# A change to a kernel

A Trainium2 kernel in Tile. Each change is traced through the code before it is run; then its result is given, and at the end why.

## The inputs

From the reference program:

~~~python
D_MODEL = 1024
BATCH = 1
SEQ = 512
DEPTH = 1
HEAD_DIM = 64
W_BR = D_MODEL // 2
N_BRANCH = 3
H_A = W_BR // HEAD_DIM
MOBA_BLOCK = 256
MOBA_TOPK = 3
MOBA_QCHUNK = 32
DIL_PAIRS = ((128, 1), (512, 4), (2048, 16))
N_DIL = len(DIL_PAIRS)
H_B = W_BR // HEAD_DIM
DIL_QCHUNK = 64
H_C = W_BR // HEAD_DIM
KV_C = 2
SWA_WINDOW = 128
N_BUCKETS = 32
REL_MAX_DIST = 2048
H_TOT = H_A + N_DIL * H_B + H_C
OFF_A = 0
OFF_B = H_A
OFF_C = H_A + N_DIL * H_B
EPS = 1e-6
NEG_INF = -1e30
SPLIT_SIZES = ([W_BR] * 4
               + [N_DIL * W_BR] * 3 + [W_BR]
               + [W_BR, KV_C * HEAD_DIM, KV_C * HEAD_DIM, W_BR]
               + [N_BRANCH * D_MODEL])
C_IN = int(sum(SPLIT_SIZES))
SPLIT_POINTS = [int(v) for v in np.cumsum(SPLIT_SIZES)[:-1]]
kernel_name = "hybrid_moba_dilated_swa_gated_trunk"
_drawn_inputs = setup_inputs
def setup_inputs(seed: int = 0) -> dict:
    key = jax.random.key(seed)
    ks = jax.random.split(key, 8)
    x = jax.random.normal(ks[0], (BATCH, SEQ, D_MODEL), jnp.float32)
    ln_g = 1.0 + 0.02 * jax.random.normal(ks[1], (DEPTH, D_MODEL), jnp.float32)
    w_in = jax.random.normal(ks[2], (DEPTH, D_MODEL, C_IN), jnp.float32) * D_MODEL ** -0.5
    qk_g = 1.0 + 0.02 * jax.random.normal(ks[3], (DEPTH, 6, HEAD_DIM), jnp.float32)
    sinks = 0.5 * jax.random.normal(ks[4], (DEPTH, H_C), jnp.float32)
    w_branch = jax.random.normal(ks[5], (DEPTH, N_BRANCH, W_BR, D_MODEL), jnp.float32) * W_BR ** -0.5
    w_out = jax.random.normal(ks[6], (DEPTH, D_MODEL, D_MODEL), jnp.float32) * D_MODEL ** -0.5
    rel_bias = 0.2 * jax.random.normal(ks[7], (H_TOT, N_BUCKETS), jnp.float32)
    return {"x": x, "ln_g": ln_g, "w_in": w_in, "qk_g": qk_g, "sinks": sinks,
            "w_branch": w_branch, "w_out": w_out, "rel_bias": rel_bias}
def setup_inputs(seed=0):
    import zlib
    import numpy as np
    out = dict(_drawn_inputs(seed))
    spreads = {}
    factors = {'ln_g': 8.0, 'qk_g': 8.0, 'sinks': 200.0, 'rel_bias': 3.859}
    for name, (base, spread) in spreads.items():
        noise = np.random.default_rng([zlib.crc32(name.encode()), seed]).standard_normal(out[name].shape)
        drawn = base * np.exp(spread * noise) if base else spread * noise
        out[name] = __import__('jax').numpy.asarray(drawn.astype(out[name].dtype))
    for name, factor in factors.items():
        out[name] = (out[name] * factor).astype(out[name].dtype)
    return out
~~~

## The kernel

This version passes the check below.

~~~python
import math
from contextlib import ExitStack
import numpy as np
import concourse.bass as bass
import concourse.tile as tile
from concourse import mybir
F32 = mybir.dt.float32
F32R = mybir.dt.float32r
AF = mybir.ActivationFunctionType
ALU = mybir.AluOpType
AX = mybir.AxisListType
PSUM = bass.MemoryType.PSUM
DRAM = bass.MemoryType.DRAM
S = 512
D = 1024
NT = 4
KT = 8
BIG = 1e30
EPS = 1e-6
WBUFS = 6
LBUFS = 4
KEEP = 2
UNITS = ("A0", "W0", "R0", "Z0", "A1", "W1", "R1", "Z1", "C0", "C1")
SPILL = [(k, h) for k in "ABC" for h in range(2) if UNITS.index(("Z" if k == "B" else k) + str(h)) < len(UNITS) - KEEP]
ORDER = "BAC"
LOEVERY = 4
RATION = {"A0": (48, 0.5), "W0": (48, 0.5), "W1": (48, 0.5), "C0": (8, 0.6), "C1": (0, 0.9)}
KINDS = ("A", "W", "C", "R", "Z")
SPAN = {
    "A": (640, 511, 1, 511),
    "W": (384, 255, 1, 128),
    "C": (384, 255, 1, 127),
    "R": (256, 127, 4, 508),
    "Z": (256, 127, 4, 508),
}
OFF = {}
_o = 0
for _k in KINDS:
    OFF[_k] = _o
    _o += SPAN[_k][0]
NOFF = _o
HEAD0 = {"A": 0, "W": 8, "R": 16, "Z": 24, "C": 32}
QA, KA, VA, GA = 0, 512, 1024, 1536
QB, KB, VB, GB = 2048, 3584, 5120, 6656
QC, KC, VC, GC = 7168, 7680, 7808, 7936
GL = 8448
def shape_constants():
    n_b, max_d = 32, 2048
    half = n_b // 2
    oh = np.zeros((32, NOFF), np.float32)
    mk = np.zeros((8, NOFF), np.float32)
    for k in KINDS:
        n, d0, step, dmax = SPAN[k]
        dist = (d0 - np.arange(n)) * step
        ok = (dist >= 0) & (dist <= dmax)
        if k == "Z":
            ok &= dist % 16 == 0
        dd = np.maximum(dist, 0)
        ratio = np.log(np.maximum(dd, 1).astype(np.float32) / np.float32(half)) / np.float32(
            math.log(max_d / half)
        )
        large = np.minimum(half + (ratio * np.float32(n_b - half)).astype(np.int32), n_b - 1)
        bucket = np.where(dd < half, dd, large)
        cols = OFF[k] + np.arange(n)
        oh[bucket[ok], cols[ok]] = -1.0
        mk[:, cols[~ok]] = BIG
    ident = np.zeros((128, 256), np.float32)
    ident[np.arange(128), np.arange(128)] = 1.0
    ident[np.arange(128), 255 - np.arange(128)] = 1.0
    em = np.zeros((128, 512), np.float32)
    for g in range(4):
        for h in range(8):
            em[32 * g + h, h * 64 : (h + 1) * 64] = 1.0
    oh = np.concatenate([oh, oh])
    return {"c_ident": ident, "c_onehot": oh, "c_mask": mk, "c_expand": em}
def perm_view(v, perm):
    if perm == "R":
        return v.rearrange("p (i r) -> p r i", r=4)
    return v.rearrange("p (t i) -> p t i", i=128)
def body(tc, x, ln_g, w_in, qk_g, sinks, w_branch, w_out, rel_bias, c_ident, c_onehot, c_mask, c_expand, out):
    nc = tc.nc
    V, A, G, T = nc.vector, nc.scalar, nc.gpsimd, nc.tensor
    x2 = x[0]
    out2 = out[0]
    win = w_in[0].rearrange("(k p) c -> p k c", p=128)
    wbr = w_branch[0].rearrange("i (k p) d -> i p k d", p=128)
    wou = w_out[0].rearrange("(k p) e -> p k e", p=128)
    top = ExitStack()
    with top:
        cp = top.enter_context(tc.tile_pool(name="const", bufs=1))
        wp = top.enter_context(tc.tile_pool(name="wts", bufs=WBUFS))
        dp = top.enter_context(tc.tile_pool(name="dscr", bufs=1, space=DRAM))
        idr = cp.tile([128, 256], F32, name="idr")
        ident, rev = idr[:, 0:128], idr[:, 128:256]
        xhi = cp.tile([128, KT, S], F32R, name="xhi")
        xlo = cp.tile([128, KT, S], F32R, name="xlo")
        emat = cp.tile([128, 512], F32R, name="emat")
        mhalf = cp.tile([128, 8], F32, name="mhalf")
        G.memset(mhalf, -0.5)
        warm = cp.tile([128, 8], F32, name="warm")
        A.activation(warm, mhalf, AF.Square)
        gn = cp.tile([128, 6], F32, name="gn")
        gq = cp.tile([128, 6], F32, name="gq")
        gqk = cp.tile([128, 6], F32, name="gqk")
        nsk = cp.tile([128, 8], F32, name="nsk")
        def split_hi(dst, src, eng=A):
            if eng is A:
                A.copy(dst, src)
            else:
                eng.tensor_copy(dst, src)
        def split_lo(dst, src, hi, eng=V):
            eng.tensor_tensor(dst, src, hi.bitcast(F32), ALU.subtract)
        def rsqrt(pool, src, n, inv, tag):
            v = pool.tile([128, n], F32, name="rv" + tag, tag="rv" + tag)
            V.tensor_scalar(v, src, inv, EPS, ALU.mult, ALU.add)
            r = pool.tile([128, n], F32, name="rr" + tag, tag="rr" + tag)
            G.tensor_tensor(r, v, mhalf[:, :n], ALU.pow)
            return r
        nw = [0]
        def load_w(pieces, kts, early=False):
            ncol = sum(n for n, _ in pieces)
            per = 1024 // ncol
            his, los = [], []
            for k0 in range(0, kts, per):
                w = wp.tile([128, per, ncol], F32, name="w32", tag="w32", bufs=LBUFS)
                o = 0
                for n, src in pieces:
                    nc.sync.dma_start(w[:, :, o : o + n], src(k0, k0 + per))
                    o += n
                hi = wp.tile([128, per, ncol], F32R, name="whi", tag="whi")
                lo = wp.tile([128, per, ncol], F32R, name="wlo", tag="wlo")
                nw[0] += 1
                split_hi(hi, w, V if early and nw[0] % 2 else A)
                split_lo(lo, w, hi, G if nw[0] % LOEVERY == 0 else V)
                his.append(hi)
                los.append(lo)
            return (lambda k: his[k // per][:, k % per]), (lambda k: los[k // per][:, k % per])
        def win_piece(c, n):
            return (n, lambda k0, k1: win[:, k0:k1, c : c + n])
        scr = dp.tile([8, NOFF], F32, name="scr")
        osp = dp.tile([len(SPILL), 128, 2, S], F32, name="osp")
        qkv = top.enter_context(tc.tile_pool(name="qkv", bufs=2))
        ps = top.enter_context(tc.tile_pool(name="ps", bufs=2, space=PSUM))
        def toep(h, kind, width):
            return bass.AP(scr.tensor, scr.offset + h * NOFF + OFF[kind], [[1, 128], [1, width]])
        def start_x():
            lrow = qkv.tile([1, D], F32, name="lrow", tag="vhi")
            nc.sync.dma_start(lrow, ln_g)
            ones = qkv.tile([1, 128], F32, name="ones", tag="sq", bufs=1)
            V.memset(ones, 1.0)
            lng = [ps.tile([128, 512], F32, name="lng", tag="po") for _ in range(2)]
            for g in range(2):
                T.matmul(lng[g], ones, lrow[:, g * 512 : g * 512 + 512], start=True, stop=True)
            xts = []
            def load_x(t):
                xt = qkv.tile([128, D], F32, name="xt", tag=("qhi", "qlo")[t % 2])
                nc.sync.dma_start(xt, x2[t * 128 : (t + 1) * 128, :])
                xts.append(xt)
            load_x(0)
            nc.sync.dma_start(idr, c_ident)
            for t in range(NT):
                if t == 1:
                    load_x(1)
                    w = loads(units[0], True)
                    load_x(2)
                    load_x(3)
                xt = xts[t]
                sq = qkv.tile([128, D], F32, name="xsq", tag="klo")
                ss = qkv.tile([128, 1], F32, name="xss", tag="xss")
                A.activation(sq, xt, AF.Square, accum_out=ss)
                r = rsqrt(qkv, ss, 1, 1.0 / D, "x")
                xn = qkv.tile([128, D], F32, name="xn", tag="khi")
                for g in range(2):
                    gs = slice(g * 512, g * 512 + 512)
                    V.scalar_tensor_tensor(xn[:, gs], xt[:, gs], r, lng[g], ALU.mult, ALU.mult)
                    pt = ps.tile([128, 4, 128], F32, name="pt", tag=("tr", "sc")[g])
                    for k in range(4):
                        T.transpose(pt[:, k], xn[:, (g * 4 + k) * 128 : (g * 4 + k + 1) * 128], ident)
                    dh = xhi[:, g * 4 : g * 4 + 4, t * 128 : (t + 1) * 128]
                    dl = xlo[:, g * 4 : g * 4 + 4, t * 128 : (t + 1) * 128]
                    split_hi(dh, pt)
                    split_lo(dl, pt, dh)
            return w
        def start_bias():
            rb = qkv.tile([64, 32], F32, name="rb", tag="qn", bufs=3)
            V.memset(rb, 0.0)
            nc.sync.dma_start(rb[:40, :], rel_bias)
            rp = ps.tile([32, 64], F32, name="rp", tag="sc")
            T.transpose(rp, rb, ident[:64, :64])
            rt = qkv.tile([64, 64], F32R, name="rt", tag="oraw", bufs=4)
            V.tensor_copy(rt[0:32], rp)
            split_lo(rt[32:64], rp, rt[0:32])
            for kinds in (("A", "W"), ("C", "R", "Z")):
                c0 = OFF[kinds[0]]
                n = sum(SPAN[k][0] for k in kinds)
                o32 = qkv.tile([64, 1024], F32, name="o32", tag="oraw", bufs=4)
                oh = qkv.tile([64, 1024], F32R, name="oh", tag="oraw", bufs=4)
                mk = qkv.tile([8, 1024], F32, name="mk", tag="oraw", bufs=4)
                fb = qkv.tile([8, 1024], F32, name="fb", tag="oraw", bufs=4)
                nc.sync.dma_start(o32[:, :n], c_onehot[:, c0 : c0 + n])
                G.tensor_copy(oh[:, :n], o32[:, :n])
                nc.sync.dma_start(mk[:, :n], c_mask[:, c0 : c0 + n])
                for k in kinds:
                    for c in range(0, SPAN[k][0], 512):
                        m = min(512, SPAN[k][0] - c)
                        o = OFF[k] + c - c0
                        pf = ps.tile([8, 512], F32, name="pf", tag="sc")
                        T.matmul(pf[:, :m], rt[:, HEAD0[k] : HEAD0[k] + 8], oh[:, o : o + m], start=True, stop=True)
                        V.tensor_tensor(fb[:, o : o + m], pf[:, :m], mk[:, o : o + m], ALU.add)
                nc.sync.dma_start(scr[:, c0 : c0 + n], fb[:, :n])
            e32 = qkv.tile([128, 512], F32, name="e32", tag="qn", bufs=3)
            nc.sync.dma_start(e32, c_expand)
            V.tensor_copy(emat, e32)
        def start_small():
            for h in range(2):
                nc.sync.dma_start(gn[h * 64 : (h + 1) * 64, :], qk_g[0].rearrange("g d -> d g"))
            V.tensor_scalar(gq, gn, -0.125, None, ALU.mult)
            V.tensor_tensor(gqk[:, 5:6], gq[:, 4:5], gn[:, 5:6], ALU.mult)
            sk = qkv.tile([128, 8], F32, name="sk", bufs=1)
            nc.sync.dma_start(sk, bass.AP(sinks.tensor, sinks.offset, [[0, 128], [1, 8]]))
            V.tensor_scalar(nsk, sk, -1.0, None, ALU.mult)
        def gate_cols(w, c, psum):
            whi, wlo = w
            for k in range(KT):
                a = whi(k)[:, c : c + 128]
                T.matmul(psum, a, xhi[:, k, :], start=(k == 0), stop=False)
                T.matmul(psum, a, xlo[:, k, :], start=False, stop=False)
                T.matmul(psum, wlo(k)[:, c : c + 128], xhi[:, k, :], start=False, stop=(k == KT - 1))
                yield
        tags_raw = ["klo", "vhi", "vlo", "khi", "qhi", "qlo"]
        raws = {}
        jobs = [("raw", br, c0) for br, c0 in ((b, {"A": GA, "B": GB, "C": GC}[b]) for b in ORDER)]
        for dh in range(2):
            for i in ["ABC".index(b) for b in ORDER]:
                jobs += [("gl", dh, i), ("br", dh, i)]
        jobs.append(("out", 0, 0))
        def job_load(n):
            if n >= len(jobs):
                return None
            ty, u, v = jobs[n]
            if ty == "raw":
                return load_w([win_piece(v, 512)], KT)
            if ty == "gl":
                return load_w([win_piece(GL + v * D + u * 512, 512)], KT)
            if ty == "br":
                return load_w([(512, lambda k0, k1: wbr[v, :, k0:k1, u * 512 : u * 512 + 512])], 4)
            return load_w([(1024, lambda k0, k1: wou[:, k0:k1, :])], KT)
        jw = {}
        def raw_columns():
            jw[0] = job_load(0)
            for n in range(3):
                br = jobs[n][1]
                jw[n + 1] = job_load(n + 1)
                for hf in range(2):
                    raw = qkv.tile([128, 2, S], F32, name="graw", tag=tags_raw[n * 2 + hf])
                    for p in range(2):
                        pj = ps.tile([128, 512], F32, name="pj", tag="pj")
                        yield from gate_cols(jw[n], (hf * 2 + p) * 128, pj)
                        A.copy(raw[:, p], pj)
                    raws[br, hf] = raw
        att = ExitStack()
        with att:
            at = att.enter_context(tc.tile_pool(name="att", bufs=2))
            zer = qkv.tile([128, 128], F32, name="zer", tag="qn", bufs=3)
            V.memset(zer, 0.0)
            revr = at.tile([128, 128], F32R, name="revr", bufs=1)
            identr = at.tile([128, 128], F32R, name="identr", bufs=1)
            ws = at.tile([128, NT, 192], F32R, name="ws", bufs=1)
            for c in range(0, 192, 32):
                G.tensor_copy(ws[:, :, c : c + 32], zer.rearrange("p (t c) -> p t c", t=NT))
            pthi = at.tile([128, 1664], F32R, name="pthi", bufs=1)
            ptlo = at.tile([128, 1664], F32R, name="ptlo", bufs=1)
            V.tensor_copy(pthi[:, 1408:1536], zer)
            V.tensor_copy(ptlo[:, 1408:1536], zer)
            def pair_tile(nm):
                return (
                    qkv.tile([128, 2, S], F32R, name=nm + "hi", tag=nm + "hi"),
                    qkv.tile([128, 2, S], F32R, name=nm + "lo", tag=nm + "lo"),
                )
            def full_tile(nm):
                return (qkv.tile([128, 2, S], F32, name=nm + "f", tag=nm + "hi"),)
            def v_tile():
                return (
                    qkv.tile([128, NT, 256], F32R, name="vhi", tag="vhi"),
                    qkv.tile([128, NT, 256], F32R, name="vlo", tag="vlo"),
                )
            def stack_queries(qn, dst, tsl):
                q3 = qn[:, :256].rearrange("p (h d) -> p h d", d=64)
                qs = qkv.tile([128, 4, 128], F32R, name="qs", tag="qn", bufs=3)
                V.tensor_copy(qs[:, :, 0:64], q3)
                V.tensor_tensor(qs[:, :, 64:128], q3, qs[:, :, 0:64].bitcast(F32), ALU.subtract)
                tr = ps.tile([128, 4, 128], F32R, name="tr", tag="tr")
                for h in range(4):
                    T.transpose(tr[:, h], qs[:, h], revr)
                tf = tr.bitcast(F32)
                for i in range(2):
                    A.copy(dst[i][:, :, tsl], tf[:, 2 * i : 2 * i + 2])
            def project(pieces, perm, w, qbuf=None):
                whi, wlo = w
                ncol = sum(p[2] for p in pieces)
                for t in range(NT):
                    tsl = slice(t * 128, (t + 1) * 128)
                    pj = ps.tile([128, 512], F32, name="pj", tag="pj")
                    for k in range(KT):
                        xh = perm_view(xhi[:, k, :], perm)[:, t]
                        xl = perm_view(xlo[:, k, :], perm)[:, t]
                        T.matmul(pj[:, :ncol], xh, whi(k), start=(k == 0), stop=False)
                        T.matmul(pj[:, :ncol], xh, wlo(k), start=False, stop=False)
                        T.matmul(pj[:, :ncol], xl, whi(k), start=False, stop=(k == KT - 1))
                        if k < KT - 1:
                            yield
                    n = sum(p[2] for p in pieces if p[0] in "qskK")
                    nh = n // 64
                    if n:
                        if qbuf is None:
                            qn = qkv.tile([128, 512], F32, name="qn", tag="qn", bufs=3)
                        else:
                            qn = qbuf[:, t]
                        A.copy(qn[:, :n], pj[:, :n])
                        sq = qkv.tile([128, 512], F32, name="sq", tag="sq", bufs=1)
                        A.activation(sq[:, :n], qn[:, :n], AF.Square)
                        ss = qkv.tile([128, 8], F32, name="ss", tag="ss")
                        V.tensor_reduce(
                            ss[:, :nh], sq[:, :n].rearrange("p (h d) -> p h d", d=64), AX.X, ALU.add
                        )
                        r = rsqrt(qkv, ss[:, :nh], nh, 1.0 / 64, str(nh))
                        q3 = qn.rearrange("p (h d) -> p h d", d=64)
                        nq = sum(p[2] for p in pieces if p[0] in "qsk") // 64
                        if nh > nq:
                            for dst, src in ((6, 5), (7, 5), (5, 4), (4, 4)):
                                V.tensor_tensor(
                                    q3[:, dst], q3[:, src], r[:, src : src + 1].broadcast_to([128, 64]), ALU.mult
                                )
                        V.tensor_tensor(
                            q3[:, :nq], q3[:, :nq], r[:, :nq].unsqueeze(2).broadcast_to([128, nq, 64]), ALU.mult
                        )
                    o = 0
                    for ty, dst, m, gc in pieces:
                        src = pj[:, o : o + m]
                        if ty == "v":
                            split_hi(dst[0][:, t, :m], src)
                            split_lo(dst[1][:, t, :m], src, dst[0][:, t, :m])
                        elif ty == "V":
                            for i in range(m // 128):
                                s3 = src[:, i * 128 : (i + 1) * 128].rearrange("p (h d) -> p h d", d=64)
                                d4 = dst[i][:, t].rearrange("p (h d) -> p h d", d=128)
                                split_hi(d4[:, :, 0:64], s3)
                                split_lo(d4[:, :, 64:128], s3, d4[:, :, 0:64])
                        else:
                            npair = 2
                            if ty == "s":
                                stack_queries(qn, dst, tsl)
                                o += m
                                continue
                            tr = ps.tile([128, 4, 128], F32, name="tr", tag="tr")
                            for p in range(npair):
                                T.transpose(tr[:, p], qn[:, o + p * 128 : o + p * 128 + 128], rev if ty == "q" else ident)
                            g = {"q": gq, "k": gn, "K": gqk}[ty][:, gc : gc + 1]
                            if len(dst) == 1:
                                A.activation(dst[0][:, :, tsl], tr[:, :npair], AF.Copy, scale=g)
                                o += m
                                continue
                            dh, dl = dst[0][:, :npair, tsl], dst[1][:, :npair, tsl]
                            A.activation(dh, tr[:, :npair], AF.Copy, scale=g)
                            V.scalar_tensor_tensor(dl, tr[:, :npair], g, dh.bitcast(F32), ALU.mult, ALU.subtract)
                        o += m
                    yield
            def mm3(o, lh, ll, rh, rl, first, last):
                T.matmul(o, lh, rh, start=first, stop=False, skip_group_check=True)
                T.matmul(o, lh, rl, start=False, stop=False, skip_group_check=True)
                return T.matmul(o, ll, rh, start=False, stop=last, skip_group_check=True)
            def strided(tl, c0, n, step):
                v = tl[:, c0 : c0 + 128]
                return bass.AP(v.tensor, v.offset, [list(v.ap[0]), [step, n], [1, 128]])
            last_exp = [None]
            def softmax_rows(lg, sc, bt, init, mcol, lcol):
                V.tensor_tensor_reduce(lg, sc, bt, 1.0, init, ALU.add, ALU.min, mcol)
                last_exp[0] = A.activation(lg, lg, AF.Exp, bias=mcol, scale=-1.0, accum_out=lcol)
            def natural_attention(kind, hf, u, stat, oraw):
                qh, ql, kh, kl, vh, vl = u
                for j in range(4):
                    h = hf * 4 + j
                    p, e = j // 2, j % 2
                    rows = slice(e * 64, e * 64 + 64)
                    bw = 512 if kind == "A" else 256
                    bt = at.tile([128, 512], F32, name="bt", tag="bt")
                    nc.sync.dma_start(bt[:, :bw], toep(h, kind, bw))
                    tr, pend, nb = None, [], 0
                    for t in range(NT):
                        k0 = 0 if kind == "A" else max(t - 1, 0)
                        nk = t - k0 + 1
                        w = nk * 128
                        wm = max(w, 256)
                        sc = ps.tile([128, 512], F32, name="sc", tag="sc")
                        qs = slice(t * 128, t * 128 + 128)
                        ks = slice(k0 * 128, k0 * 128 + wm)
                        if kind == "C":
                            qc = (qh, ql)[p]
                            T.matmul(sc[:, :wm], qc[:, e, qs], kh[:, hf, ks], start=True, stop=False)
                            pe = T.matmul(sc[:, :wm], qc[0:64, e, qs], kl[0:64, hf, ks], start=False, stop=True)
                        else:
                            pe = mm3(sc[:, :wm], qh[rows, p, qs], ql[rows, p, qs], kh[rows, p, ks], kl[rows, p, ks], True, True)
                        yield pe
                        lg = at.tile([128, 512], F32, name="lg", tag="lg")
                        lcol, mcol = stat(t, j)
                        softmax_rows(
                            lg[:, :w], sc[:, :w], bt[:, bw - w : bw],
                            nsk[:, h : h + 1] if kind == "C" else 3.0e38, mcol, lcol,
                        )
                        if tr is None:
                            tr, pend, nb = ps.tile([128, 4, 128], F32, name="tr", tag="tr"), [], 0
                        for b in range(nk):
                            pe = T.transpose(tr[:, nb + b], lg[:, b * 128 : (b + 1) * 128], rev)
                        yield pe
                        pend.append((t, k0, nk, nb))
                        nb += nk
                        nxt = (t + 2) if kind == "A" else 2
                        if t == NT - 1 or nb + nxt > 4:
                            for tt, kk, nn, bb in pend:
                                c0 = kk * 384 + tt * 128
                                if nn == 1:
                                    dh, dl, sp = pthi[:, c0 : c0 + 128], ptlo[:, c0 : c0 + 128], tr[:, bb]
                                else:
                                    dh, dl = strided(pthi, c0, nn, 384), strided(ptlo, c0, nn, 384)
                                    sp = tr[:, bb : bb + nn]
                                split_hi(dh, sp)
                                split_lo(dl, sp, dh)
                            tr = None
                    po = ps.tile([128, 512], F32, name="po", tag="po")
                    if kind == "A":
                        order = [(0, 0, 512), (1, 128, 512), (2, 256, 512), (3, 256, 512)]
                    else:
                        order = [(0, 0, 256), (1, 128, 384), (2, 256, 512), (3, 256, 512)]
                    vt, vc = (vh, hf) if kind == "C" else ((vh, vl)[p], e)
                    for ii, (kt, a, b) in enumerate(order):
                        c0 = kt * 384
                        for pt in (pthi, ptlo):
                            pe = T.matmul(
                                po[:, a:b], vt[:, kt, vc * 128 : vc * 128 + 128], pt[:, c0 + a : c0 + b],
                                start=(ii == 0 and pt is pthi), stop=(ii == 3 and pt is ptlo), skip_group_check=True,
                            )
                    A.copy(oraw[rows, p, :], po[64:128, :])
                    V.tensor_tensor(oraw[rows, p, :], po[0:64, :], oraw[rows, p, :], ALU.add)
                    yield pe
            def residue_attention(kind, hf, u, stat, oraw):
                qf, kf, vh, vl = u
                for p in range(2):
                    scs, bts = [], []
                    for e in range(2):
                        bt = at.tile([128, 512], F32, name="bt", tag="bt")
                        nc.sync.dma_start(bt[:, :128], toep(hf * 4 + p * 2 + e, kind, 128))
                        bts.append(bt[:, :128])
                        scs.append(ps.tile([128, NT, 128], F32, name="sc", tag="sc"))
                    for t in range(NT):
                        for e in range(2):
                            rows = slice(e * 64, e * 64 + 64)
                            qs = slice(t * 128, t * 128 + 128)
                            T.matmul(scs[e][:, t], qf[rows, p, qs], kf[rows, p, qs], start=True, stop=True)
                    for jj in range(2):
                        lg = at.tile([128, 512], F32, name="lg", tag="lg")
                        for e in range(2):
                            for j2 in range(2):
                                t = jj * 2 + j2
                                c = (j2 * 2 + e) * 128
                                lcol, mcol = stat(t, p * 2 + e)
                                softmax_rows(lg[:, c : c + 128], scs[e][:, t], bts[e], 3.0e38, mcol, lcol)
                        tr = ps.tile([128, 4, 128], F32, name="tr", tag="tr")
                        for b in range(4):
                            T.transpose(tr[:, b], lg[:, b * 128 : (b + 1) * 128], rev)
                        tf = tr.rearrange("p a b -> p (a b)")
                        dsl = slice(jj * 512, jj * 512 + 512) if jj == 0 else slice(512, 1024)
                        split_hi(pthi[:, dsl], tf)
                        split_lo(ptlo[:, dsl], tf, pthi[:, dsl])
                    for jj in range(2):
                        po = ps.tile([128, 2, 2, 128], F32, name="po", tag="po")
                        for j2 in range(2):
                            t = jj * 2 + j2
                            vs = slice(p * 128, p * 128 + 128)
                            mm3(
                                po[:, j2].rearrange("p a b -> p (a b)"), vh[:, t, vs], vl[:, t, vs],
                                pthi[:, t * 256 : t * 256 + 256], ptlo[:, t * 256 : t * 256 + 256], True, True,
                            )
                        for e in range(2):
                            rows = slice(e * 64, e * 64 + 64)
                            dst = perm_view(oraw[rows, p, :], "R")
                            A.copy(dst[:, jj * 2 : jj * 2 + 2], po[rows, :, e, :])
                    yield None
            def spread(vals, hf, order, use):
                ng = len(vals)
                for g, v in enumerate(vals):
                    c = 64 * g + hf * 4
                    h = ws[:, :, c : c + 4]
                    V.tensor_copy(h, v)
                    split_lo(ws[:, :, c + 32 : c + 36], v, h)
                wst = []
                for g0 in range(0, ng, 2):
                    n = 64 * min(2, ng - g0)
                    tr = ps.tile([128, NT, 128], F32R, name="trs", tag="po")
                    for t in range(NT):
                        T.transpose(tr[:n, t], ws[:, t, 64 * g0 : 64 * g0 + n], order)
                    wt = at.tile([128, S], F32R, name="wst", tag="wst", bufs=2)
                    V.tensor_copy(wt[:n], tr[:n].bitcast(F32).rearrange("p a b -> p (a b)"))
                    wst.append(wt)
                for p in range(2):
                    for g in range(ng):
                        rows = slice(64 * (g % 2), 64 * (g % 2) + 64)
                        pb = ps.tile([128, 512], F32, name="pb", tag="po")
                        es = emat[rows, (hf * 2 + p) * 128 : (hf * 2 + p + 1) * 128]
                        T.matmul(pb, es, wst[g // 2][rows, :], start=True, stop=True)
                        use(p, g, pb)
            def stat_tile(tag, bufs):
                st = at.tile([128, NT, 96], F32, name=tag, tag=tag, bufs=bufs)
                G.memset(st, 0.0)
                return st
            def stat_fn(sl, sm, hf, g):
                def f(t, j):
                    c = 32 * g + hf * 4 + j
                    return sl[:, t, c : c + 1], sm[:, t, c : c + 1]
                return f
            def oraw_tile():
                return qkv.tile([128, 2, S], F32, name="oraw", tag="oraw", bufs=4)
            units = [(k, int(h), max("WRZ".find(k), 0)) for k, h in UNITS]
            def loads(unit, early=False):
                kind, hf, gi = unit
                c = hf * 256
                if kind == "C":
                    if hf == 0:
                        return [load_w([win_piece(QC, 256), win_piece(KC, 256)], KT)]
                    return [load_w([win_piece(QC + 256, 256)], KT)]
                if kind == "A":
                    q, k, v = QA, KA, VA
                else:
                    q, k, v = QB + gi * 512, KB + gi * 512, VB + gi * 512
                return [load_w([win_piece(q + c, 256), win_piece(k + c, 256)], KT, early), load_w([win_piece(v + c, 256)], KT)]
            osum = {}
            def finish(br, hf, o):
                if (br, hf) in SPILL:
                    nc.sync.dma_start(osp[SPILL.index((br, hf))], o)
                else:
                    osum[br, hf] = o
            bstate = {}
            cstate = {}
            uq = {}
            def unit_project(ui, ws):
                kind, hf, gi = units[ui]
                perm = "R" if kind in "RZ" else "N"
                if kind == "C":
                    q = pair_tile("q")
                    if hf == 0:
                        cstate["k"], cstate["v"] = pair_tile("k"), v_tile()
                        pieces = [("s", q, 256, 4), ("K", cstate["k"], 128, 5), ("V", cstate["v"], 128, 0)]
                        qb = None
                    else:
                        pieces = [("s", q, 256, 4)]
                        qb = qkv.tile([128, NT, 256], F32, name="qb", tag="khi")
                    uq[ui] = q + cstate["k"] + cstate["v"]
                    yield from project(pieces, perm, ws[0], qb)
                else:
                    gc = 0 if kind == "A" else 2
                    mk_ = full_tile if kind in "RZ" else pair_tile
                    q, k, v = mk_("q"), mk_("k"), v_tile()
                    uq[ui] = q + k + v
                    yield from project([("q", q, 256, gc), ("k", k, 256, gc + 1)], perm, ws[0])
                    yield from project([("v" if kind in "RZ" else "V", v, 256, 0)], perm, ws[1])
            def run(gen):
                for _ in gen:
                    pass
            fill = iter(())
            for ui, (kind, hf, gi) in enumerate(units):
                if ui == 0:
                    wnext = start_x()
                    start_small()
                    V.tensor_copy(revr, rev)
                    V.tensor_copy(identr, ident)
                if ui not in uq:
                    run(unit_project(ui, wnext))
                    if ui == 0:
                        start_bias()
                    wnext = loads(units[ui + 1]) if ui + 1 < len(units) else None
                u = uq[ui]
                oraw = oraw_tile()
                if kind in "WRZ":
                    if len(bstate.get("o", {})) % 3 == 0:
                        bstate["st"] = (stat_tile("sl", 2), stat_tile("sm", 1))
                        bstate["o"] = {}
                    sl, sm = bstate["st"]
                    bstate["o"][gi] = oraw
                else:
                    sl = stat_tile("sl", 2)
                    sm = sl[:, :, 32:]
                stat = stat_fn(sl, sm, hf, gi)
                steps = (residue_attention if kind in "RZ" else natural_attention)(kind, hf, u, stat, oraw)
                name = kind + str(hf)
                if name in RATION:
                    ahead, share = RATION[name]
                    if name == "C0":
                        run(unit_project(ui + 1, wnext))
                        fill = raw_columns()
                    elif name != "C1":
                        fill = unit_project(ui + 1, wnext)
                    for _ in range(ahead):
                        next(fill, None)
                    got = 0.0
                    for pe in steps:
                        got += share
                        with tc.issue_after(pe.ins):
                            while got >= 1:
                                next(fill, None)
                                got -= 1
                    if name != "C0":
                        run(fill)
                    if name[0] != "C":
                        wnext = loads(units[ui + 2]) if ui + 2 < len(units) else None
                else:
                    run(steps)
                if kind in "AC":
                    l = sl[:, :, hf * 4 : hf * 4 + 4]
                    if kind == "C":
                        ex = at.tile([128, NT, 4], F32, name="ex", tag="ex")
                        nb = nsk[:, hf * 4 : hf * 4 + 4].unsqueeze(1).broadcast_to([128, NT, 4])
                        V.tensor_tensor(ex, sm[:, :, hf * 4 : hf * 4 + 4], nb, ALU.subtract)
                        last_exp[0] = A.activation(ex, ex, AF.Exp)
                        V.tensor_tensor(l, l, ex, ALU.add)
                    V.reciprocal(l, l)
                    spread([l], hf, revr, lambda p, g, pb: V.tensor_tensor(oraw[:, p], oraw[:, p], pb, ALU.mult))
                    finish(kind, hf, oraw)
                elif len(bstate["o"]) == 3:
                    for s_ in (sl, sm):
                        tr = ps.tile([96, NT, 128], F32, name="trs", tag="po")
                        for t in range(NT):
                            T.transpose(tr[:, t], s_[:, t], rev)
                        un = at.tile([96, S], F32, name="un", tag="bt")
                        for g, pm in enumerate("NRR"):
                            rows = slice(32 * g, 32 * g + 32)
                            A.copy(perm_view(un[rows, :], pm), tr[rows])
                        tb = ps.tile([128, NT, 96], F32, name="trb", tag="po")
                        for t in range(NT):
                            T.transpose(tb[:, t], un[:, t * 128 : (t + 1) * 128], ident[:96, :96])
                        V.tensor_copy(s_, tb)
                    ln, mn = sl, sm
                    cs = [slice(32 * g + hf * 4, 32 * g + hf * 4 + 4) for g in range(3)]
                    mm = at.tile([128, NT, 4], F32, name="mm", tag="mm")
                    den = at.tile([128, NT, 4], F32, name="den", tag="den")
                    tmp = at.tile([128, NT, 4], F32, name="tmp", tag="tmp")
                    V.tensor_tensor(mm, mn[:, :, cs[0]], mn[:, :, cs[1]], ALU.min)
                    V.tensor_tensor(mm, mm, mn[:, :, cs[2]], ALU.min)
                    for g in range(3):
                        V.tensor_tensor(mn[:, :, cs[g]], mm, mn[:, :, cs[g]], ALU.subtract)
                        last_exp[0] = A.activation(mn[:, :, cs[g]], mn[:, :, cs[g]], AF.Exp)
                        if g == 0:
                            V.tensor_tensor(den, ln[:, :, cs[g]], mn[:, :, cs[g]], ALU.mult)
                        else:
                            V.tensor_tensor(tmp, ln[:, :, cs[g]], mn[:, :, cs[g]], ALU.mult)
                            V.tensor_tensor(den, den, tmp, ALU.add)
                    V.reciprocal(den, den)
                    for g in range(3):
                        V.tensor_tensor(mn[:, :, cs[g]], mn[:, :, cs[g]], den, ALU.mult)
                    og = bstate["o"]
                    def use(p, g, pb, og=og):
                        V.tensor_tensor(og[g][:, p], og[g][:, p], pb, ALU.mult)
                        if g:
                            G.tensor_tensor(og[0][:, p], og[0][:, p], og[g][:, p], ALU.add)
                    spread([mn[:, :, cs[g]] for g in range(3)], hf, identr, use)
                    finish("B", hf, og[0])
        gp = top.enter_context(tc.tile_pool(name="gate", bufs=2, reuse_waits="tile"))
        bhi, blo = {}, {}
        if not raws:
            for _ in raw_columns():
                pass
        slots = ["qhi", "qlo", "khi", "klo", "vhi", "vlo", "qhi", "qlo", "khi", "klo", "vhi", None]
        with tc.issue_after(last_exp[0].ins):
            for br in ORDER:
                for hf in range(2):
                    raw = raws[br, hf]
                    if (br, hf) in SPILL:
                        o = qkv.tile([128, 2, S], F32, name="oback", tag="oraw", bufs=4)
                        nc.sync.dma_start(o, osp[SPILL.index((br, hf))])
                    else:
                        o = osum[br, hf]
                    for p in range(2):
                        sg = gp.tile([128, S], F32, name="sg", tag="gsg", bufs=4)
                        A.activation(sg, raw[:, p], AF.Sigmoid)
                        G.tensor_tensor(sg, sg, raw[:, p], ALU.mult)
                        V.tensor_tensor(o[:, p], sg, o[:, p], ALU.mult)
                    parts = []
                    for _ in range(2):
                        tag = slots.pop(0)
                        if tag:
                            parts.append(qkv.tile([128, 2, S], F32R, name="bp", tag=tag))
                        else:
                            parts.append(gp.tile([128, 2, S], F32R, name="bp", tag="bp", bufs=1))
                    split_hi(parts[0], o)
                    split_lo(parts[1], o, parts[0])
                    bhi["ABC".index(br), hf], blo["ABC".index(br), hf] = parts
        wnext = jw[3]
        mhi, mlo = [], []
        for n in range(3, len(jobs) - 1):
            ty, dh, i = jobs[n]
            w, wnext = wnext, job_load(n + 1)
            if ty == "gl":
                if i == "ABC".index(ORDER[0]):
                    mg = gp.tile([128, 4, S], F32, name="mg", bufs=1)
                sgs = []
                for dc in range(4):
                    pj = ps.tile([128, 512], F32, name="pj", tag="pj")
                    for _ in gate_cols(w, dc * 128, pj):
                        pass
                    sg = gp.tile([128, S], F32, name="gsg", tag="gsg", bufs=4)
                    A.activation(sg, pj, AF.Sigmoid)
                    sgs.append(sg)
            else:
                for dc in range(4):
                    po = ps.tile([128, 512], F32, name="po", tag="po")
                    for k in range(4):
                        a = w[0](k)[:, dc * 128 : dc * 128 + 128]
                        bh, bl = bhi[i, k // 2][:, k % 2], blo[i, k // 2][:, k % 2]
                        T.matmul(po, a, bh, start=(k == 0), stop=False)
                        T.matmul(po, a, bl, start=False, stop=False)
                        T.matmul(po, w[1](k)[:, dc * 128 : dc * 128 + 128], bh, start=False, stop=(k == 3))
                    if i == "ABC".index(ORDER[0]):
                        V.tensor_tensor(mg[:, dc], po, sgs[dc], ALU.mult)
                    else:
                        V.tensor_tensor(sgs[dc], po, sgs[dc], ALU.mult)
                        V.tensor_tensor(mg[:, dc], mg[:, dc], sgs[dc], ALU.add)
                    if i == "ABC".index(ORDER[2]):
                        if dc % 2 == 0:
                            for lst in (mhi, mlo):
                                pool, tag, nb = (gp, "mx", 4) if len(lst) >= 2 else (qkv, "oraw", 4)
                                lst.append(pool.tile([128, 2, S], F32R, name="mm", tag=tag, bufs=nb))
                        split_hi(mhi[-1][:, dc % 2], mg[:, dc])
                        split_lo(mlo[-1][:, dc % 2], mg[:, dc], mhi[-1][:, dc % 2])
        tags_ps = ["pj", "pj", "tr", "tr", "sc", "sc", "po", "po"]
        acc = [ps.tile([128, 512], F32, name="acc", tag=tags_ps[i]) for i in range(8)]
        wo = wnext
        def out_mm(k, t):
            tsl = slice(t * 128, (t + 1) * 128)
            for part, ws in ((mhi, (0, 1)), (mlo, (0,))):
                for e in range(2):
                    es = slice(e * 512, e * 512 + 512)
                    for q in ws:
                        T.matmul(
                            acc[t * 2 + e], part[k // 2][:, k % 2, tsl], wo[q](k)[:, es],
                            start=(k == 0 and q == 0 and part is mhi), stop=(k == KT - 1 and part is mlo),
                        )
        for k in range(KT - 2):
            for t in range(NT):
                out_mm(k, t)
        for t in range(NT):
            for k in range(KT - 2, KT):
                out_mm(k, t)
        for t in range(NT):
            xr = qkv.tile([128, D], F32, name="xr", tag=("qhi", "qlo")[t % 2])
            nc.sync.dma_start(xr, x2[t * 128 : (t + 1) * 128, :])
            for e in range(2):
                es = slice(e * 512, e * 512 + 512)
                V.tensor_tensor(xr[:, es], acc[t * 2 + e], xr[:, es], ALU.add)
                nc.sync.dma_start(out2[t * 128 : (t + 1) * 128, es], xr[:, es])
_INS = ["x", "ln_g", "w_in", "qk_g", "sinks", "w_branch", "w_out", "rel_bias"]
def kernel(**inputs):
    import concourse.bacc as _bacc
    import concourse.tile as _tile
    from concourse.bass_utils import run_bass_kernel_spmd as _run
    nc = _bacc.Bacc("TRN2", target_bir_lowering=False, num_devices=1)
    arrays, args = {}, []
    src = {n: inputs[n] for n in _INS}
    src.update(shape_constants())
    for name, a in src.items():
        a = np.ascontiguousarray(a)
        arrays[f"in_{name}"] = a
        args.append(nc.dram_tensor(f"in_{name}", a.shape, mybir.dt.from_np(a.dtype), kind="ExternalInput").ap())
    args.append(nc.dram_tensor("out_0", (1, S, D), F32, kind="ExternalOutput").ap())
    with _tile.TileContext(nc, schedule_with_timeline_sim=True) as tc:
        body(tc, *args)
    r = _run(nc, [arrays], core_ids=[0])
    return r.results[0]["out_0"]
~~~

## The check

Each version is built for the chip and then run in the instruction-level simulator with its race detector on. The run must end, and the outputs must be finite and agree with the reference within bounds. A version can fail by a data race, a semaphore race, a deadlock, NaN or inf, wrong values, a read of memory that it has not written, or a refusal by the build. The simulator fills memory that was never written with NaN and refuses most reads of bytes that still belong to an earlier tile. Tile gives a tile its slot at its first write; tiles of one tag take their slots in the order in which the code first writes them, while other ready work may be reordered; a deadlock over slots is found when the kernel is built.

## Change 1, to the kernel above

~~~diff
--- before.py
+++ after.py
@@ -24,7 +24,7 @@
 SPILL = [(k, h) for k in "ABC" for h in range(2) if UNITS.index(("Z" if k == "B" else k) + str(h)) < len(UNITS) - KEEP]
 ORDER = "BAC"
 LOEVERY = 4
-RATION = {"A0": (48, 0.5), "W0": (48, 0.5), "W1": (48, 0.5), "C0": (8, 0.6), "C1": (0, 0.9)}
+RATION = {"A0": (52, 0.5), "W0": (52, 0.5), "W1": (52, 0.5), "C0": (8, 0.6), "C1": (0, 0.9)}
 KINDS = ("A", "W", "C", "R", "Z")
 SPAN = {
     "A": (640, 511, 1, 511),
@@ -131,7 +131,7 @@
                 lo = wp.tile([128, per, ncol], F32R, name="wlo", tag="wlo")
                 nw[0] += 1
                 split_hi(hi, w, V if early and nw[0] % 2 else A)
-                split_lo(lo, w, hi, G if nw[0] % LOEVERY == 0 else V)
+                split_lo(lo, w, hi, G if nw[0] % (2 if early else LOEVERY) == 0 else V)
                 his.append(hi)
                 los.append(lo)
             return (lambda k: his[k // per][:, k % per]), (lambda k: los[k // per][:, k % per])
@@ -668,8 +668,8 @@
             for _ in raw_columns():
                 pass
         slots = ["qhi", "qlo", "khi", "klo", "vhi", "vlo", "qhi", "qlo", "khi", "klo", "vhi", None]
-        with tc.issue_after(last_exp[0].ins):
-            for br in ORDER:
+        def silu(br):
+            with tc.issue_after(last_exp[0].ins):
                 for hf in range(2):
                     raw = raws[br, hf]
                     if (br, hf) in SPILL:
@@ -698,6 +698,8 @@
             ty, dh, i = jobs[n]
             w, wnext = wnext, job_load(n + 1)
             if ty == "gl":
+                if dh == 0:
+                    silu("ABC"[i])
                 if i == "ABC".index(ORDER[0]):
                     mg = gp.tile([128, 4, S], F32, name="mg", bufs=1)
                 sgs = []
~~~

### Trace

1. Hunks in order.
 - `RATION`: A0, W0 and W1 go from 48 to 52 steps of `fill` pulled ahead.
 - `split_lo` in `load_w`: with `early`, every second `wlo` goes to G instead of every fourth. Tags `w32`, `whi`, `wlo`.
 - The SiLU block becomes `silu(br)`. It touches `gsg` (4 slots), `oraw` (4), the six `qkv` tags (2 each) and `bp` (1).
 - The job loop calls `silu("ABC"[i])` at each `gl` job with `dh == 0`, after `job_load(n + 1)`.

2. RATION. During A0, `fill` is `unit_project(1, wnext)`. `project` yields 8 times per t, so 32 for q/k and 32 for v, 64 in all. The first 52 pulls reach t=2 of the v projection, where 48 stopped after t=1. The rest come from the 0.5 share and `run(fill)`. `next(fill, None)` tolerates exhaustion, and the projection's order of writes is unchanged. Closed.

3. The early split. Only the first `load_w` of unit A0 passes `early`. Its 512 columns give `per = 2`, so four chunks with `nw` = 1..4. G now takes 2 and 4; before it took only 4. The operands `w`, `hi.bitcast(F32)` and `lo` are all SBUF, and the Trainium skill bars GPSIMD from PSUM. Closed.

4. Names for the moved block. `ORDER = "BAC"`, so the `dh == 0` jobs are gl B, br B, gl A, br A, gl C, br C. `silu` fills `bhi` and `blo` before the `br` that reads them. `slots.pop(0)` still runs in B, A, C order, twelve pops. `last_exp[0].ins` is the same earlier activation, so its edge points backward. No missing name.

5. Weights: does calling `silu` after `job_load` change `whi`/`wlo`? A gl job has 4 chunks and a br job 2, total 6 = `WBUFS`, as before. These tags are not touched by `silu`.

6. `oraw`. `SPILL` holds A0, A1, B0, B1 (Z0 at index 3 and Z1 at 7 are below 8). C0 and C1 stay in two slots; `oback` tiles use the other two. The four `oraw` tiles of `mhi`/`mlo` are first written in br C, after silu C has consumed both. No problem in this tag alone.

7. The `qkv` tags. `tags_raw` with n over B, A, C puts raw B0 in klo, B1 in vhi, A0 in vlo, A1 in khi, C0 in qhi, C1 in qlo. Parts by `slots`: B0 → qhi, qlo; B1 → khi, klo; A0 → vhi, vlo; A1 → qhi, qlo; C0 → khi, klo; C1 → vhi, bp.
 At qhi, one slot holds raw C0 and the other, left by unit C1's queries, goes to B0's hi part. B0's parts are read by br B at `dh` 0 and again at `dh` 1. A1's hi part is the third tenant, so it needs raw C0 released.

8. Who releases raw C0? Its readers are `A.activation(sg, raw[:, p], AF.Sigmoid)` and `G.tensor_tensor(sg, sg, raw[:, p], ALU.mult)` in silu C. In the old block these followed A1's parts in code, but needed only `gsg` slots. Those came free through earlier `V.tensor_tensor(o[:, p], sg, o[:, p], ALU.mult)`, so they could run ahead of A1's split. That is what let the old order proceed.

9. Question: can silu C's sigmoids still run ahead? Between silu A and silu C the code now first writes the four `gsg` tiles of gl A: `sg = gp.tile([128, S], F32, name="gsg", tag="gsg", bufs=4)`, one per dc. Tag order means they precede silu C's `sg`. Together they take all 4 slots.
 Each is freed only by br A: `V.tensor_tensor(sgs[dc], po, sgs[dc], ALU.mult)` and the add into `mg`. Even dc=0 needs `po` complete through k=3, where `bhi[i, k // 2]` is `bhi[0, 1]`, A1's hi part.

10. The ring: A1 hi's first write waits for raw C0's qhi slot. Raw C0 waits for silu C's sigmoid. That sigmoid waits for a `gsg` slot. The `gsg` slots wait for br A. br A waits for A1's hi part.
 Escape through B0's qhi slot? It is freed by br B at `dh` 1, which multiplies by gl B `dh` 1 sigmoids, first written in `gsg` after silu C's. Its matmuls alone could release B0, but their `po` results queue on tag `po` (2 slots) behind br A's `po` tiles, which wait as above. No escape. qlo has the same ring with raw C1.

11. Remaining: `mg`, `mx`, the accumulators and the output come later and are not reached.

12. Weighing. Hunks 1 and 2 close. The slot ring of step 10 follows from tag order and slot counts, so no reordering avoids it. The forecast is a deadlock over slots, found while the kernel is built.

Verdict before the run: it deadlocks (chance of passing: 3 in 100).

### Result

The version deadlocked.

~~~text
DeadlockException: Deadlock detected!
Tile bp_6294 (needed by I-6296, InstTensorCopy from kernel.py::108) is waiting for a slot of tag 'qhi' of pool 'qkv' (bufs=2); all of that tag's slots are held by bp_6051, graw_5899.
Tile sg_6502 (needed by I-6503, InstActivation from kernel.py::682) is waiting for a slot of tag 'gsg' of pool 'gate' (bufs=4); all of that tag's slots are held by gsg_6323, gsg_6350, gsg_6377, gsg_6404.
Tile whi_6492 (needed by I-6494, InstTensorCopy from kernel.py::108) is waiting for a slot of tag 'whi' (without tag= or offset=, a tile's tag is its name) of pool 'wts' (bufs=6); all of that tag's slots are held by whi_6260, whi_6266, whi_6408, whi_6414, whi_6420, whi_6426.
Tile po_6460 (needed by I-6461, InstMatmult from kernel.py::719) is waiting for a slot of tag 'po' (without tag= or offset=, a tile's tag is its name) of pool 'ps' (bufs=2); all of that tag's slots are held by po_6430, po_6445.
Tile w32_6646 (needed by I-6647, InstDMACopy from kernel.py::128) is waiting for a slot of tag 'w32' (without tag= or offset=, a tile's tag is its name) of pool 'wts' (bufs=4); all of that tag's slots are held by w32_6490, w32_6496, w32_6634, w32_6640.
Tile pj_6580 (needed by I-6581, InstMatmult from kernel.py::226) is waiting for a slot of tag 'pj' (without tag= or offset=, a tile's tag is its name) of pool 'ps' (bufs=2); all of that tag's slots are held by pj_6526, pj_6553.
If the tiles on a line above must be live at the same time, raise bufs= for their tag or give some of them another tag.
  line 774, in kernel: with _tile.TileContext(nc, schedule_with_timeline_sim=True) as tc:
~~~

## Trying a fix

Step 10 found this ring: `bp_6294` is A1's hi part, `bp_6051` and `graw_5899` are B0's hi part and raw C0, and `sg_6502` is silu C's first, behind gl A's four `gsg` tiles. Silu C must precede those tiles in tag order.

~~~diff
--- before.py
+++ after.py
@@ -699,6 +699,7 @@
             w, wnext = wnext, job_load(n + 1)
             if ty == "gl":
-                if dh == 0:
-                    silu("ABC"[i])
+                if dh == 0 and i != "ABC".index(ORDER[2]):
+                    for br in ORDER[:1] if i == "ABC".index(ORDER[0]) else ORDER[1:]:
+                        silu(br)
                 if i == "ABC".index(ORDER[0]):
                     mg = gp.tile([128, 4, S], F32, name="mg", bufs=1)
~~~

Silu B stays at gl B; silu A and C run at gl A, before its `gsg` tiles. Br B needs only B's parts and frees gl B's four slots; the SiLU products then recycle them, releasing raw C0 and C1 for A1's parts. Pops stay B, A, C and no space is added. The risk is an unseen ring through `oraw`, but C0 and C1 keep two slots while the `oback` tiles pass through the other two. Chance of passing: 91 in 100.

The patched version passed the check.

The run confirms that writing silu C's `sg` tiles before gl A's breaks the ring; the patched version was not run on a chip. The patch cures the fault for the check and keeps silu B and silu A at their own `gl` jobs, but gives up silu C's deferral to gl C. The ration and early-split hunks passed together with it. The "must" of the try is too wide: a tag of its own for `sg` in `silu` would break the same wait, if space allows, but it was not run.

## Why change 1 failed

The rule comes from the stated Tile behaviour, tag order of first writes, plus the slot counts in the code: where a new tenant has no other slot to take, the reader that must release the old tenant may not wait for a slot of a tag whose slots are all held until the new tenant is consumed.

In the passing kernel the whole SiLU block preceded the loop, so its `sg` tiles came before any gl sigmoid in `gsg`.

On a chip. The build stops while the instructions are being ordered, so no program exists and nothing reaches a chip.

The trace in hindsight. Step 11 is false for the `mg` of `dh` 0: it is made at gl B and first written by br B at `dh` 0, which runs before the ring closes at br A; `mx`, the accumulators and the output do come later. Step 10 decided it, on the tag map of step 7 and the four `gsg` slots of step 9. The counts of 64 pulls, 4 early chunks and 4 + 2 = 6 weight slots also agree with the code. The qlo ring with raw C1 is not in the message but follows from the same lists. The pass of the patched version shows that the ration and early-split hunks, which it keeps, cause no failure beside that patch.

To carry over. When a block is split and moved into a loop that shares its tags, list for each reused slot the last reader of its old tenant, and check that this reader does not itself wait on a tag whose slots are all held until the new tenant is consumed, unless another slot comes free for the new tenant.
